# A change to a kernel

A Trainium2 kernel in raw Bass. Each change is traced through the code before it is run; then its result is given, and at the end why.

## The inputs

From the reference program:

~~~python
D_MODEL = 1024
BATCH = 1
SEQ = 256
DEPTH = 1
HEAD_DIM = 64
H_SB = 6
H_MOBA = 5
H_DSA = 5
W_SB = H_SB * HEAD_DIM
W_MOBA = H_MOBA * HEAD_DIM
W_DSA = H_DSA * HEAD_DIM
MOBA_BLOCK = 256
MOBA_TOPK = 3
MOBA_Q_CHUNK = 64
DSA_TOPK_MAX = 256
IDX_HEADS = 8
IDX_DIM = 64
Q_BLOCK = 128
D_FF = -(-8 * D_MODEL // (3 * 256)) * 256
N_BRANCH = 3
D_IN = 3 * W_SB + 3 * W_MOBA + 3 * W_DSA + IDX_HEADS * IDX_DIM + IDX_DIM + IDX_HEADS + N_BRANCH * D_MODEL
RMS_EPS = 1e-6
NEG_BIG = -1e30
ALIBI_HEADS = H_MOBA + H_DSA
kernel_name = "hybrid_sb_moba_dsa_adaln_sandwich"
_drawn_inputs = setup_inputs
def setup_inputs(seed: int = 0) -> dict:
    key = jax.random.key(seed)
    ks = jax.random.split(key, 16)
    nrm = lambda k, shape, s: jax.random.normal(k, shape, jnp.float32) * s
    L, D = DEPTH, D_MODEL
    return {
        "x": nrm(ks[0], (BATCH, SEQ, D), 1.0),
        "c": nrm(ks[1], (BATCH, D), 1.0),
        "w_ada": nrm(ks[2], (L, D, 6 * D), 0.5 * D ** -0.5),
        "b_ada": nrm(ks[3], (L, 6 * D), 0.01),
        "g_pre_mix": 1.0 + nrm(ks[4], (L, D), 0.02),
        "g_post_mix": 1.0 + nrm(ks[5], (L, D), 0.02),
        "w_in": nrm(ks[6], (L, D, D_IN), D ** -0.5),
        "b_gate": nrm(ks[7], (L, N_BRANCH * D), 0.01),
        "w_proj_sb": nrm(ks[8], (L, W_SB, D), W_SB ** -0.5),
        "w_proj_moba": nrm(ks[9], (L, W_MOBA, D), W_MOBA ** -0.5),
        "w_proj_dsa": nrm(ks[10], (L, W_DSA, D), W_DSA ** -0.5),
        "w_o": nrm(ks[11], (L, D, D), D ** -0.5),
        "g_pre_ffn": 1.0 + nrm(ks[12], (L, D), 0.02),
        "g_post_ffn": 1.0 + nrm(ks[13], (L, D), 0.02),
        "w_up": nrm(ks[14], (L, D, 2 * D_FF), D ** -0.5),
        "w_down": nrm(ks[15], (L, D_FF, D), D_FF ** -0.5),
    }
def setup_inputs(seed=0):
    import zlib
    import numpy as np
    out = dict(_drawn_inputs(seed))
    spreads = {}
    factors = {'b_ada': 2.875,
     'g_pre_mix': 2.873,
     'g_post_mix': 8.0,
     'b_gate': 21.505,
     'g_pre_ffn': 22.579,
     'g_post_ffn': 33.176}
    for name, (base, spread) in spreads.items():
        noise = np.random.default_rng([zlib.crc32(name.encode()), seed]).standard_normal(out[name].shape)
        drawn = base * np.exp(spread * noise) if base else spread * noise
        out[name] = __import__('jax').numpy.asarray(drawn.astype(out[name].dtype))
    for name, factor in factors.items():
        out[name] = (out[name] * factor).astype(out[name].dtype)
    return out
~~~

## The kernel

This version passes the check below. Parts that the changes do not touch are left out, as marked.

~~~python
from contextlib import ExitStack
import concourse.bass as bass
from concourse import mybir
F32 = mybir.dt.float32
F32R = mybir.dt.float32r
ALU = mybir.AluOpType
ACT = mybir.ActivationFunctionType
AX_X = mybir.AxisListType.X
P = 128
D = 1024
KC = D // P
S = 256
TT = S // P
HD = 64
H_SB, H_MB, H_DS, H_IX = 6, 5, 5, 8
W_SB, W_MB, W_DS, W_IX = H_SB * HD, H_MB * HD, H_DS * HD, H_IX * HD
FF = 2816
TOPK = min(256, S // 4)
EPS = 1e-6
SCALE = HD ** -0.5
MASKED = -1e30
TAKEN = -3e38
SLOPES = [2.0 ** (-8.0 * (i + 1) / (H_MB + H_DS)) for i in range(H_MB + H_DS)]
CAUSAL = 3 * P
BANK = 512
sizes = [W_SB] * 3 + [W_MB] * 3 + [W_DS] * 3 + [W_IX, HD, H_IX, 3 * D]
offs = [sum(sizes[:i]) for i in range(len(sizes))]
(O_QSB, O_KSB, O_VSB, O_QMB, O_KMB, O_VMB, O_QDS, O_KDS, O_VDS, O_QIX, O_KIX, O_WIX, O_GATE) = offs
T_QIX, T_KIX, T_QMB, T_KMB, T_QSB, T_KSB, T_QDS, T_KDS = 0, 4, 5, 8, 11, 14, 17, 20
V_MB, V_SB, V_DS = 0, W_MB, W_MB + W_SB
GATE_BLOCKS = 3 * D // BANK
MIX_BLOCKS = [(O_KIX, HD + H_IX), (O_QIX, W_IX), (O_QMB, W_MB - HD), (O_KMB - HD, HD + W_MB), (O_VMB, W_MB),
              (O_QSB, W_SB), (O_KSB, W_SB), (O_VSB, W_SB), (O_QDS, W_DS - HD), (O_KDS - HD, HD + W_DS), (O_VDS, W_DS)]
MIX_BLOCKS += [(O_GATE + BANK * i, BANK) for i in range(GATE_BLOCKS)]
KEY_BLOCKS = (3, 9)
N_MIX = len(MIX_BLOCKS)
PROJ_COLS = 256
N_PROJ = D // PROJ_COLS
B_PROJ = N_MIX
B_WO = B_PROJ + N_PROJ
B_FFN = B_WO + 2
FSTEP = 2 * P
N_FFN = FF // FSTEP
def mix_units():
    units = []
    def features(b, tile, cols, base=0):
        for n, c in enumerate(range(0, cols, P)):
            units.append((b, "features", base + c, min(P, cols - c), tile + n))
    def tokens(b, what, base, cols, dest):
        for t in range(TT):
            units.append((b, what, base, cols, (t, dest)))
    def keys(b, tq, tk, cols):
        features(b, tk, cols - HD)
        units.append((b, "last head", cols - HD, P, (tk + cols // P, tq + cols // P)))
# ... lines 55 to 68 left out
UNITS = mix_units()
N_UNITS = len(UNITS)
FIRST_GATE = N_UNITS - 3 * D // P
UNITS_DONE = [max(n for n, u in enumerate(UNITS) if u[0] == b) + 1 for b in range(N_MIX)]
PROJ_DONE = [N_UNITS + 2 * (i + 1) for i in range(N_PROJ)]
WO_DONE = [PROJ_DONE[-1] + 4, PROJ_DONE[-1] + 6]
BLOCK_DONE = UNITS_DONE + PROJ_DONE + WO_DONE
def y_done(t, n):
    return PROJ_DONE[-1] + 3 * t + 2 + n
O_CHUNK = {"mb": [3, 3, 4, 4, 7], "sb": [0, 0, 1, 1, 2, 2], "ds": [5, 5, 6, 6, 8]}
N_OCH = 9
FULL_OCH = 7
BRANCH_CHUNKS = {"sb": [0, 1, 2], "mb": [3, 4, 7], "ds": [5, 6, 8]}
HEADS = [("mb", h, T_QMB, T_KMB, V_MB) for h in range(H_MB)]
HEADS += [("sb", h, T_QSB, T_KSB, V_SB) for h in range(H_SB)]
HEADS += [("ds", h, T_QDS, T_KDS, V_DS) for h in range(H_DS)]
N_HEADS = len(HEADS)
HEAD_START = 13
HEAD_EVERY = 2
SCORES_AT = {HEAD_START + HEAD_EVERY * n: n for n in range(N_HEADS)}
EXP_AT = {u + 1: n for u, n in SCORES_AT.items()}
NORM_AT = {u + 2: n for u, n in SCORES_AT.items()}
SECOND_AT = {u + 3: n for u, n in SCORES_AT.items()}
PAIRS = [(n, n + 1) for n in range(N_HEADS - 1) if HEADS[n][0] == HEADS[n + 1][0] and HEADS[n][1] % 2 == 0]
OUTPUT_AT = {}
# ... lines 94 to 98 left out
TOGETHER_AT = {u: (n, n + 1) if (n, n + 1) in PAIRS else (n,) for u, n in SCORES_AT.items() if (n - 1, n) not in PAIRS}
LOGITS_AT = {5 + h: h for h in range(H_IX)}
LOGIT_PAIR_AT = {5 + 2 * j: j for j in range(H_IX // 2)}
TOPK_ROUNDS = TOPK // 8
ROUND_AT = {25 + r: r for r in range(TOPK_ROUNDS)}
N_SOFT = H_MB + H_DS
SOFT_NO = {n: i for i, n in enumerate(n for n in range(N_HEADS) if HEADS[n][0] != "sb")}
SB_FIRST = H_MB
SB_NO = {n: i for i, n in enumerate(n for n in range(N_HEADS) if HEADS[n][0] == "sb")}
def z_place(n):
    branch, h = HEADS[n][0:2]
    if branch == "mb":
        return 2 + n % 2
    if branch == "sb":
        return 2 + h % 4
    return (5, 4, 2, 3, 2)[h]
Z_BEFORE = {n: max([m for m in range(n) if z_place(m) == z_place(n)], default=None) for n in range(N_HEADS)}
def softs_before(n):
    return sum(1 for m in SOFT_NO if m < n)
def pieces_at():
    plan = {}
    for b in range(N_MIX):
        us = [n for n, u in enumerate(UNITS) if u[0] == b]
        for q in range(4):
            plan.setdefault(us[q * len(us) // 4], []).append((b + 1, q))
    return plan
PIECES_AT = pieces_at()
ADA_COLS = 4 * BANK
ADA_UNIT = [2, 4, 6, 9, 12, 15, 18, 22, 25, 28, 31, 34, 37, 40, 43, 46]
ADA_AT = {u: n for n, u in enumerate(ADA_UNIT)}
SUM_AT = {ADA_UNIT[g * KC - 1] + 2: g for g in (1, 2)}
TURN_AT = {u + 1: g for u, g in SUM_AT.items()}
COLUMNS_AT = {u + 1: g for u, g in TURN_AT.items()}
MERGE_PIECES = [[(1, q) for q in range(4)]]
MERGE_PIECES += [[(f // 2 + 2, 0), (f // 2 + 2, 1)] if f % 2 else [(f // 2 + 1, 2), (f // 2 + 1, 3)] for f in range(1, KC - 1)]
MERGE_PIECES += [[(KC // 2 + 1, q) for q in range(4)]]
SPREADS = [(1, 0, 0), (1, 0, 1), (2, 1, 0), (2, 1, 1)]
VEC_GATE, VEC_ADA, VEC_PRE_MIX, VEC_POST_MIX, VEC_PRE_FFN, VEC_POST_FFN, VEC_END = (
    0, 3 * KC, 9 * KC, 10 * KC, 11 * KC, 12 * KC, 13 * KC)
SIGMOID_FROM = max(EXP_AT) + 4
EARLY_GATES = SIGMOID_FROM - FIRST_GATE
SIGMOID_BATCHES = 3
def raw_uses():
    uses = [("ada", u) for u in range(2)]
    uses += [("block", b) for b in range(B_FFN)]
    return uses
RAW = raw_uses()
N_RAW = len(RAW)
LOADS = {b: 1 for b in range(B_FFN)}
LOADS.update({b: 7 for b in range(B_PROJ, B_WO)})
LOADS.update({b: 2 for b in KEY_BLOCKS})
def raw_arrivals():
    count, out = [0, 0], []
    for r, (kind, b) in enumerate(RAW):
        count[r % 2] += 16 * (1 if kind == "ada" else LOADS[b])
        out.append(count[r % 2])
    return out, count
RAW_ARRIVED, RAW_COUNT = raw_arrivals()
RAW_OF_BLOCK = {b: r for r, (kind, b) in enumerate(RAW) if kind == "block"}
def decoder_layer(nc, x, c, w_ada, b_ada, g_pre_mix, g_post_mix, w_in, b_gate, w_proj_sb,
                  w_proj_moba, w_proj_dsa, w_o, g_pre_ffn, g_post_ffn, w_up, w_down, out):
    ctx = ExitStack()
    with ctx:
        def sb(name, shape, dt=F32, scope=ctx):
            return scope.enter_context(nc.sbuf_tensor(name, shape, dt))
        def sem(name):
            return ctx.enter_context(nc.semaphore(name))
# ... lines 166 to 172 left out
        hx = xn[:, :, :].rearrange("p t (k n) -> p t k n", n=P)
        ada_part = xn[:, :, :].rearrange("p t n -> p (t n)")
        diag = [xn[:, t, D - P:D] for t in range(TT)]
        h32 = xn[:, :, :].rearrange("p t (k n) -> p (t k) n", n=S)
        ident = sb("ident", [P, P])
        ccol = sb("ccol", [P, KC])
        csil = sb("csil", [P, KC])
        crep = sb("crep", [P, KC, 32])
        col = [sb(f"col{g}", [P, 16]) for g in range(3)]
        ssq = sb("ssq", [P, 8, 2])
        var, root_, rinv = (sb(name, [P, 8]) for name in ("var", "root", "rinv"))
        warm = sb("warm", [P, 1])
        mix = ExitStack()
        v = sb("v", [P, TT, D], scope=mix)
        qk = sb("qk", [P, 3 * KC, S], scope=mix)
        gates = qk
        ohi = sb("ohi", [P, N_OCH, S], F32R, scope=mix)
        olo = sb("olo", [P, FULL_OCH, S], F32R, scope=mix)
        acc = sb("acc", [P, ADA_COLS], scope=mix)
        spread = [acc[:, BANK * i:BANK * (i + 1)] for i in range(len(SPREADS))]
        mrow = sb("mrow", [P, BANK], scope=mix)
        wix = sb("wix", [P, TT, H_IX], scope=mix)
        dist = sb("dist", [P, CAUSAL], scope=mix)
        dsel = sb("dsel", [P, CAUSAL], scope=mix)
        tri = sb("tri", [P, P], scope=mix)
# ... lines 198 to 203 left out
        top8 = sb("top8", [P, TT, 8], scope=mix)
        bufa = [sb(f"bufa{i}", [P, CAUSAL], scope=mix) for i in range(2)]
        bufp = [sb(f"bufp{i}", [P, CAUSAL], scope=mix) for i in range(2)]
        buft = [sb(f"buft{i}", [P, CAUSAL], scope=mix) for i in range(2)]
        smax = sb("smax", [P, 2, TT], scope=mix)
        ssum = sb("ssum", [P, 2, TT], scope=mix)
        gp = [[b[:, 0:S] for b in bufs] for bufs in ((bufa[0], bufa[1], bufp[0]), (bufp[1], buft[0], buft[1]))]
        mix.close()
        start = ExitStack()
# ... lines 213 to 223 left out
        psum = ctx.enter_context(nc.psum_tensor("psum", [P, 8, BANK], F32))
        bank = [psum[:, i, :] for i in range(8)]
        B_UNIT, B_Z, B_T, B_ADA, B_O = 0, 2, 4, 5, 6
        B_ROWS = (7, B_ADA, B_T)
        B_Y = ((6, 0), (4, 6))
        B_TURNED = (2, 4)
        ada_in = [sem(f"ada_in{k}") for k in range(KC // 2, KC)]
        part_in = sem("part_in")
        raw_in = [sem(f"raw_in{i}") for i in range(2)]
        down_in = [sem(f"down_in{i}") for i in range(2)]
        pool_step = sem("pool_step")
        x_in, c_in, stored = sem("x_in"), sem("c_in"), sem("stored")
        consts = sem("consts")
        w_hi, w_lo = sem("w_hi"), sem("w_lo")
        units = sem("units")
        unit_read = sem("unit_read")
        gemv = sem("gemv")
        acc_done = sem("acc_done")
        summed = sem("summed")
        m_ready, m_turned = sem("m_ready"), sem("m_turned")
        c_ready = sem("c_ready")
        act_step, dve_step = sem("act_step"), sem("dve_step")
        ss_ready, var_ready, sqrt_ready, xn_ready = sem("ss_ready"), sem("var_ready"), sem("sqrt_ready"), sem("xn_ready")
        x_turned, h_act, h_dve, h_hi, h_lo = sem("x_turned"), sem("h_act"), sem("h_dve"), sem("h_hi"), sem("h_lo")
        wix_turned, wix_ready, dve_scaled = sem("wix_turned"), sem("wix_ready"), sem("dve_scaled")
# ... lines 249 to 270 left out
        def turned(c):
            return bank[(2, 3, 4, 6)[c % 4]][:, S * (c // 4):S * (c // 4 + 1)]
        def block_view(buf, b):
            if b < N_MIX:
                n = MIX_BLOCKS[b][1]
                return buf[:, 0:KC * n].rearrange("p (k n) -> p k n", n=n)
            if b < B_WO:
                return buf[:, 0:N_OCH * PROJ_COLS].rearrange("p (k n) -> p k n", n=PROJ_COLS)
            if b < B_FFN:
                return buf[:, :].rearrange("p (k n) -> p k n", n=D)
            return buf[:, :].rearrange("p (k n) -> p k n", n=BANK)
        def block_parts(b):
            every = slice(None)
            if b == 1:
                return [(P, every, slice(P * q, P * (q + 1))) for q in range(4)]
            if b < N_MIX or b >= B_FFN:
                return [(P, slice(2 * q, 2 * q + 2), every) for q in range(4)]
            if b < B_WO:
                return [(P, slice(0, 3), every), (P, slice(3, 5), every), (P, slice(5, FULL_OCH), every),
                        (P, slice(FULL_OCH, N_OCH), every)]
            return [(P, slice(q, q + 1), every) for q in range(4)]
        def hold(b):
            return BLOCK_DONE[b - 2] if b >= 2 else 0
        @block.sync
        def _(sp):
# ... lines 296 to 344 left out
            def load_step(i, slot, first, third=False):
                view = block_view(raw[slot], B_FFN).rearrange("p k (a n) -> p k a n", a=2)
                if first:
                    sp.wait_ge(w_hi, 4 * (B_WO + 1 + i))
                    sp.wait_ge(w_lo, 4 * (B_WO + 1 + i))
                elif third:
                    sp.wait_ge(up_done, 2)
                else:
                    sp.wait_ge(up_hi, 4 * (i - 2))
                    sp.wait_ge(up_lo, 4 * (i - 2))
                for a in range(2):
                    sp.dma_start(view[:, :, a, :], up_dram[:, :, bass.ds(i * FSTEP + FF * a, FSTEP)]).then_inc(raw_in[slot], 16)
                if first:
                    sp.wait_ge(units, BLOCK_DONE[B_WO - 1])
                    sp.wait_ge(merged, KC)
                else:
                    sp.wait_ge(d_hi, i - 1)
                    sp.wait_ge(d_lo, i - 1)
                sp.dma_start(draw[slot][:, :, :], down_dram[:, bass.ds(2 * i, 2), :]).then_inc(down_in[slot], 16)
            load_step(0, 1, True)
            load_step(1, 0, True)
            load_step(2, 1, False, True)
            with sp.Fori(3, N_FFN - 1, 2) as i:
                load_step(i, 0, False)
                load_step(i + 1, 1, False)
            for t in range(TT):
                for n in range(2):
                    cols = slice(BANK * n, BANK * (n + 1))
                    sp.wait_ge(x_new, 4 + 2 * t + n + 1)
                    sp.dma_start(out_dram[:, t, cols], xt[:, t, cols]).then_inc(stored, 16)
            sp.wait_ge(stored, 16 * 2 * TT)
        @block.gpsimd
        def _(pool):
            pool.memset(ident[:, :], 0.0).then_inc(consts, 1)
            pool.memset(tri[:, :], -1.0).then_inc(consts, 1)
            pool.memset(neg1[:, :], -1.0).then_inc(consts, 1)
            pool.iota(bufa[0][:, 0:P].bitcast(mybir.dt.int32), pattern=[[1, P]], base=0, channel_multiplier=-1).then_inc(consts, 1)
            pool.iota(bufa[0][:, P:CAUSAL].bitcast(mybir.dt.int32), pattern=[[1, 2 * P]], base=-P, channel_multiplier=-1).then_inc(consts, 1)
            pool.wait_ge(consts, 5)
            pool.affine_select(out=ident[:, :], in_=ident[:, :], compare_op=ALU.not_equal, fill=1.0,
                               base=0, pattern=[[-1, P]], channel_multiplier=1).then_inc(consts, 1)
            pool.affine_select(out=tri[:, :], in_=tri[:, :], compare_op=ALU.is_ge, fill=0.0,
                               base=0, pattern=[[-1, P]], channel_multiplier=1).then_inc(consts, 1)
            pool.tensor_copy(dist[:, :], bufa[0][:, :].bitcast(mybir.dt.int32)).then_inc(consts, 1)
            pool.wait_ge(consts, 8)
            for c0 in (0, 2 * P):
                pool.affine_select(out=dist[:, c0:c0 + P], in_=dist[:, c0:c0 + P], compare_op=ALU.is_ge, fill=MASKED,
                                   base=0, pattern=[[-1, P]], channel_multiplier=1).then_inc(consts, 1)
            def load_part(n):
                if n == 0:
                    pool.wait_ge(h_lo, 4)
                else:
                    pool.wait_ge(acc_done, n)
                pool.dma_start(ada_part, ada_dram[:, n % KC, ADA_COLS * (1 + n // KC):ADA_COLS * (2 + n // KC)]).then_inc(part_in, 16)
            load_part(0)
            for u in range(N_UNITS):
                if u == max(LOGITS_AT):
                    pool.wait_ge(score_added, TT * H_IX)
                    for c0 in (0, 2 * P):
# ... lines 404 to 423 left out
            def spread_diag(i):
                g, vector, half = SPREADS[i]
                pool.wait_ge(summed, 3)
                pool.wait_ge(col_ready, g + 1)
                for c in range(4):
                    k = KC * vector + 4 * half + c
                    ins = pool.tensor_scalar(spread[i][:, P * c:P * (c + 1)], ident[:, :], col[g][:, k:k + 1], -1.0, ALU.mult, ALU.mult)
                ins.then_inc(diag_ready, 1)
            for i in range(3):
                spread_diag(i)
            def merge_lo(f):
                pool.wait_ge(m_hi, f + 1)
                pool.tensor_tensor(hlo[:, f, :], h32[:, f, :], hhi[:, f, :].bitcast(F32), ALU.subtract).then_inc(m_lo, 1)
            for f in range(KC):
                g = gp[f % 2]
                pool.wait_ge(gated, 3 * f + 2)
                pool.tensor_tensor(g[0], g[0], g[1], ALU.add).then_inc(pool_step, 1)
                pool.wait_ge(gated, 3 * (f + 1))
                pool.wait_ge(pool_step, f + 1)
                pool.tensor_tensor(h32[:, f, :], g[0], g[2], ALU.add).then_inc(merged, 1)
                if f == 0:
                    spread_diag(3)
# ... lines 446 to 449 left out
        def _(act):
            steps = [0]
            def then(ins):
                steps[0] += 1
                ins.then_inc(act_step, 1)
                act.wait_ge(act_step, steps[0])
            def cut_hi(b, q):
                if q == 0:
                    r = RAW_OF_BLOCK[b]
                    act.wait_ge(raw_in[r % 2], RAW_ARRIVED[r])
                    if b >= 2:
                        act.wait_ge(units, hold(b))
                r = RAW_OF_BLOCK[b]
                p, chunks, cols = block_parts(b)[q]
                act.activation(block_view(whi[b % 2], b)[0:p, chunks, cols], block_view(raw[r % 2], b)[0:p, chunks, cols],
                               ACT.Copy).then_inc(w_hi, 1)
            def square_sum(j, n, src, squares):
                act.activation(squares, src, ACT.Square, accum_out=ssq[:, j, n:n + 1]).then_inc(ss_ready, 1)
            def root(j):
                act.wait_ge(var_ready, j + 1)
                act.activation(root_[:, j:j + 1], var[:, j:j + 1], ACT.Sqrt).then_inc(sqrt_ready, 1)
            def load_roots():
                act.activation(warm[:, :], csil[:, 0:1], ACT.Sqrt, scale=0.0, bias=1.0)
            def modulate(t):
                j = TT + t
                act.wait_ge(x_turned, 2 * j + 1)
                act.wait_ge(col_ready, 3)
                for c in range(4):
                    ins = act.activation(hx[:, t, c, :], bank[B_TURNED[t]][:, P * c:P * (c + 1)], ACT.Identity,
                                         bias=col[1][:, 8 + c:9 + c], scale=col[2][:, c:c + 1])
                ins.then_inc(h_act, 1)
            def cut_h(t):
                j, tokens = TT + t, slice(P * t, P * (t + 1))
                for half, ready in enumerate((h_act, h_dve)):
                    act.wait_ge(ready, 4 + t + 1)
                    act.activation(hhi[:, 4 * half:4 * half + 4, tokens], hx[:, t, 4 * half:4 * half + 4, :],
                                   ACT.Copy).then_inc(h_hi, 1)
            def take_unit(u):
                b, what, c0, n, dest = UNITS[u]
                src = bank[B_UNIT + u % 2]
                act.wait_ge(units, u + 1)
                if what == "index keys and weights":
                    act.activation(qk[0:HD, dest, :], src[0:HD, 0:S], ACT.Copy)
                    act.activation(qk[HD:2 * HD, dest, :], src[0:HD, 0:S], ACT.Copy)
                    ins = act.activation(wixt[HD:n, :], src[HD:n, 0:S], ACT.Copy)
                elif what == "features":
                    scale = SCALE if T_QSB <= dest < T_KSB else 1.0
                    ins = act.activation(qk[0:n, dest, :], src[0:n, 0:S], ACT.Copy, scale=scale)
                elif what == "last head":
                    for part in range(2):
                        ins = act.activation(qk[0:HD, dest[part], :], src[HD * part:HD * (part + 1), 0:S], ACT.Copy)
                elif what == "values":
                    ins = act.activation(v[:, dest[0], dest[1]:dest[1] + n], src[:, 0:n], ACT.Copy)
                else:
                    if u == FIRST_GATE:
                        act.wait_ge(vec_ready, 1)
                    ins = act.activation(gates[:, dest, :], src[:, 0:S], ACT.Sigmoid if u >= SIGMOID_FROM else ACT.Identity,
                                         bias=vecs[:, VEC_GATE + dest:VEC_GATE + dest + 1])
                ins.then_inc(unit_read, 1)
            act.wait_ge(c_in, 16)
            act.activation(csil[:, :], ccol[:, :], ACT.Silu).then_inc(c_ready, 1)
            act.wait_ge(c_ready, 1)
            load_roots()
            act.wait_ge(x_in, 16 * TT)
            for t in range(TT):
                for n in range(2):
                    cols = slice(BANK * n, BANK * (n + 1))
                    square_sum(t, n, xt[:, t, cols], xn[:, t, cols])
            for t in range(TT):
                root(t)
            act.preload_act_table_set("natural_log_exp_and_others")
            for q in range(4):
# ... lines 522 to 524 left out
            for pair in range(4):
                c = 2 * pair
                act.activation(h32[:, c, :], turned(c), ACT.Identity, bias=col[0][:, c:c + 1],
                               scale=col[0][:, 8 + c:9 + c]).then_inc(h_act, 1)
                act.wait_ge(h_act, pair + 1)
                act.wait_ge(h_dve, pair + 1)
                act.activation(hhi[:, 2 * pair:2 * pair + 2, :], h32[:, 2 * pair:2 * pair + 2, :], ACT.Copy).then_inc(h_hi, 1)
            for u in range(N_UNITS):
                for b, q in PIECES_AT.get(u, []):
                    cut_hi(b, q)
                if u in EXP_AT and EXP_AT[u] in SB_NO:
# ... lines 536 to 539 left out
                    z = bank[z_place(n)][:, 0:CAUSAL]
                    e = bufa[n % 2][:, :]
                    if n >= 2:
                        act.wait_ge(sp_ready if n - 2 in SB_NO else p_ready, (SB_NO[n - 2] + 1) if n - 2 in SB_NO else SOFT_NO[n - 2] + 1)
# ... lines 544 to 567 left out
                for n in OUTPUT_AT.get(u, ()):
                    p0, ch = HD * (HEADS[n][1] % 2), O_CHUNK[HEADS[n][0]][HEADS[n][1]]
                    act.wait_ge(o_ready, n + 1)
                    act.activation(ohi[p0:p0 + HD, ch, :], bank[B_O + n % 2][p0:p0 + HD, 0:S], ACT.Copy).then_inc(o_hi, 1)
                if u in SECOND_AT:
                    n = SECOND_AT[u]
# ... lines 574 to 578 left out
                    else:
                        act.wait_ge(p_turned, SOFT_NO[n] + 1)
                        act.activation(buft[n % 2][:, :], bank[B_T][:, 0:CAUSAL], ACT.Copy).then_inc(pt_ready, 1)
                if SIGMOID_FROM <= u < SIGMOID_FROM + SIGMOID_BATCHES:
                    i = u - SIGMOID_FROM
# ... lines 584 to 587 left out
            for f in range(KC):
# ... lines 589 to 591 left out
                act.wait_ge(units, N_UNITS)
                act.activation(hhi[:, f, :], h32[:, f, :], ACT.Copy).then_inc(m_hi, 1)
                if 1 <= f <= len(SPREADS):
                    g, _, half = SPREADS[f - 1]
                    act.wait_ge(m_spread, f)
                    act.activation(gb[g][:, BANK * half:BANK * (half + 1)], bank[6 + half][:, :], ACT.Copy).then_inc(gb_ready, 1)
            load_roots()
            def cut_up_hi(i, slot, q, first=False):
                if q == 0:
                    act.wait_ge(raw_in[slot], RAW_COUNT[slot] + 16 * (i + 1 + slot))
                    if first:
                        act.wait_ge(units, BLOCK_DONE[B_WO + 1])
                    else:
                        act.wait_ge(up_done, 2 * (i - 1))
                act.activation(block_view(whi[slot], B_FFN)[:, 2 * q:2 * q + 2, :],
                               block_view(raw[slot], B_FFN)[:, 2 * q:2 * q + 2, :], ACT.Copy).then_inc(up_hi, 1)
            def cut_down_hi(i, slot, first=False):
                act.wait_ge(down_in[slot], 8 * (i + 1 + slot))
                if not first:
                    act.wait_ge(down_done, i - 1)
                act.activation(dhi[slot][:, :, :], draw[slot][:, :, :], ACT.Copy).then_inc(d_hi, 1)
            def norm_y(k, t):
                j = 2 + 2 * t if k == 0 else 6 + t
                for n in range(2):
                    if k == 0:
                        act.wait_ge(units, y_done(t, n))
                    else:
                        act.wait_ge(down_done, N_FFN - 2 + 2 * t + n + 1)
                    square_sum(j, n, bank[B_Y[k][t] + n][:, :], squares[n])
                    if k == 0 and t == 1 and n == 0:
                        modulate(0)
                root(j)
            def norm_new_x(t):
                for n in range(2):
                    act.wait_ge(x_new, 2 * t + n + 1)
                    square_sum(3 + 2 * t, n, xt[:, t, BANK * n:BANK * (n + 1)], squares[n])
                root(3 + 2 * t)
# ... lines 629 to 636 left out
            def silu_tile(i, slot, j):
                act.wait_ge(up_done, 2 * i + j + 1)
                act.activation(fsil[slot][:, j, :], bank[2 * (1 - slot) + j][:, 0:S], ACT.Silu).then_inc(silu_done, 1)
            def f_part(i, slot, j):
                act.wait_ge(f_ready, 2 * i + j + 1)
                act.activation(fhi[slot][:, j, :], fsil[slot][:, j, :], ACT.Copy).then_inc(f_hi, 1)
            def step(i, slot, first, last):
                if not last:
# ... lines 645 to 667 left out
        def _(dve):
            steps = [0]
            def then(ins):
                steps[0] += 1
                ins.then_inc(dve_step, 1)
                dve.wait_ge(dve_step, steps[0])
            def cut_lo(b, q):
                dve.wait_ge(w_hi, 4 * b + q + 1)
                r = RAW_OF_BLOCK[b]
                p, chunks, cols = block_parts(b)[q]
                dve.tensor_tensor(block_view(wlo[b % 2], b)[0:p, chunks, cols], block_view(raw[r % 2], b)[0:p, chunks, cols],
                                  block_view(whi[b % 2], b)[0:p, chunks, cols].bitcast(F32), ALU.subtract).then_inc(w_lo, 1)
            def inverse_root(j, meanwhile=lambda: None):
                v, r, t = var[:, j:j + 1], rinv[:, j:j + 1], root_[:, j:j + 1]
                dve.wait_ge(ss_ready, 2 * j + 1)
                then(dve.tensor_scalar(v, ssq[:, j, 0:1], 1.0 / D, EPS, ALU.mult, ALU.add))
                dve.wait_ge(ss_ready, 2 * j + 2)
                dve.scalar_tensor_tensor(v, ssq[:, j, 1:2], 1.0 / D, v, ALU.mult, ALU.add).then_inc(var_ready, 1)
                meanwhile()
                dve.wait_ge(sqrt_ready, j + 1)
                then(dve.reciprocal(r, t))
                then(dve.tensor_scalar(t, v, r, r, ALU.mult, ALU.mult))
                then(dve.tensor_scalar(t, t, -0.5, 1.5, ALU.mult, ALU.add))
                then(dve.tensor_scalar(r, r, t, None, ALU.mult))
            def spread_root(j, t):
                dve.tensor_scalar(diag[t], ident[:, :], rinv[:, j:j + 1], None, ALU.mult).then_inc(xn_ready, 1)
            def modulate(t):
                j = TT + t
                dve.wait_ge(x_turned, 2 * j + 2)
                for c in range(4, 8):
                    ins = dve.tensor_scalar(hx[:, t, c, :], bank[B_TURNED[t] + 1][:, P * (c - 4):P * (c - 3)], col[2][:, c:c + 1],
                                            col[1][:, 8 + c:9 + c], ALU.mult, ALU.add)
                ins.then_inc(h_dve, 1)
            def cut_h(t):
                j, tokens = TT + t, slice(P * t, P * (t + 1))
                for half in range(2):
                    dve.wait_ge(h_hi, 2 * j + half + 1)
                    dve.tensor_tensor(hlo[:, 4 * half:4 * half + 4, tokens], hx[:, t, 4 * half:4 * half + 4, :],
                                      hhi[:, 4 * half:4 * half + 4, tokens].bitcast(F32), ALU.subtract).then_inc(h_lo, 1)
            def columns(g):
# ... lines 708 to 710 left out
                turned_sums = bank[B_ROWS[g]][:, :].rearrange("p (c j r) -> p j c r", c=4, j=4)[:, :, :, 0]
                then(dve.tensor_tensor(m.rearrange("p (j c) -> p j c", j=4), vecs[:, bias:bias + 2 * KC].rearrange("p (j c) -> p j c", j=4),
                                       turned_sums, ALU.add if g == 0 else ALU.subtract))
                if g == 0:
                    ins = dve.scalar_tensor_tensor(second, second, 1.0, vecs[:, VEC_PRE_MIX:VEC_PRE_MIX + KC], ALU.add, ALU.mult)
                elif g == 1:
                    ins = dve.tensor_tensor(first, first, vecs[:, VEC_POST_MIX:VEC_POST_MIX + KC], ALU.mult)
                else:
                    then(dve.scalar_tensor_tensor(first, first, 1.0, vecs[:, VEC_PRE_FFN:VEC_PRE_FFN + KC], ALU.add, ALU.mult))
                    ins = dve.tensor_tensor(second, second, vecs[:, VEC_POST_FFN:VEC_POST_FFN + KC], ALU.mult)
                then(ins)
                dve.sem_inc(col_ready, 1)
            def accumulate(n):
                k = n % KC
                dve.wait_ge(part_in, 16 * (n + 1))
                if n == 0:
                    ins = dve.tensor_scalar(acc[:, :], ada_part, csil[:, 0:1], None, ALU.mult)
                elif k == 0:
                    dve.wait_ge(summed, n // KC + 1)
                    ins = dve.tensor_scalar(acc[:, :], ada_part, csil[:, 0:1], None, ALU.mult)
                else:
                    dve.wait_ge(acc_done, n)
                    ins = dve.scalar_tensor_tensor(acc[:, :], ada_part, csil[:, k:k + 1], acc[:, :], ALU.mult, ALU.add)
                ins.then_inc(acc_done, 1)
            def rows(g):
                dve.wait_ge(summed, g + 1)
                dve.tensor_copy(mrow[:, :], bank[B_ADA][:, :]).then_inc(m_ready, 1)
            dve.wait_ge(c_ready, 1)
            dve.tensor_copy(crep[:, :, :], csil[:, :, None].to_broadcast([P, KC, 32])).then_inc(c_ready, 1)
            for t in range(TT):
                inverse_root(t)
            dve.wait_ge(consts, 7)
            for t in range(TT):
                spread_root(t, t)
            dve.wait_ge(vec_turned, 1)
            then(dve.tensor_copy(vecs[:, :], bank[0][:, 0:VEC_END]))
            dve.sem_inc(vec_ready, 1)
            rows(0)
            for q in range(4):
                cut_lo(0, q)
            columns(0)
            dve.wait_ge(x_turned, 2 * TT)
            def odd_chunk(pair):
                c = 2 * pair + 1
                dve.tensor_scalar(h32[:, c, :], turned(c), col[0][:, 8 + c:9 + c], col[0][:, c:c + 1],
                                  ALU.mult, ALU.add).then_inc(h_dve, 1)
            odd_chunk(0)
            for pair in range(4):
# ... lines 759 to 761 left out
                dve.tensor_tensor(hlo[:, 2 * pair:2 * pair + 2, :], h32[:, 2 * pair:2 * pair + 2, :],
                                  hhi[:, 2 * pair:2 * pair + 2, :].bitcast(F32), ALU.subtract).then_inc(h_lo, 1)
            def reach(n):
                return dsel if HEADS[n][0] == "ds" else dist
            for u in range(N_UNITS):
                for b, q in PIECES_AT.get(u, []):
# ... lines 768 to 791 left out
                if u in NORM_AT and NORM_AT[u] in SOFT_NO:
                    n = NORM_AT[u]
                    i = SOFT_NO[n]
                    dve.wait_ge(exp_ready, i + 1)
                    then(dve.reciprocal(ssum[:, n % 2, :], ssum[:, n % 2, :]))
                    for t, (c0, c1) in enumerate(((0, P), (P, CAUSAL))):
                        ins = dve.tensor_scalar(bufp[n % 2][:, c0:c1], bufp[n % 2][:, c0:c1], ssum[:, n % 2, t:t + 1], None, ALU.mult)
                    ins.then_inc(p_ready, 1)
                if u in EXP_AT and EXP_AT[u] in SB_NO:
# ... lines 801 to 804 left out
                    if n >= 2:
                        if n - 2 in SB_NO:
                            dve.wait_ge(sums, SB_NO[n - 2] + 1)
                        else:
                            dve.wait_ge(p_turned, SOFT_NO[n - 2] + 1)
                    dve.scalar_tensor_tensor(bufp[n % 2][:, :], z, 0.0, bufa[n % 2][:, :], ALU.max, ALU.add).then_inc(sp_ready, 1)
                if u in SCORES_AT and SCORES_AT[u] in SOFT_NO:
                    n = SCORES_AT[u]
                    branch, h = HEADS[n][0:2]
                    z = bank[z_place(n)][:, 0:CAUSAL]
                    i = SOFT_NO[n]
                    slope = SLOPES[2 * h + (branch == "ds")]
                    dve.wait_ge(z_ready, n + 1)
                    if n == 0:
                        dve.wait_ge(consts, 10)
                    then(dve.scalar_tensor_tensor(bufa[n % 2][:, :], z, SCALE / slope, reach(n)[:, :], ALU.mult, ALU.add))
                    for t, (c0, c1) in enumerate(((0, P), (P, CAUSAL))):
                        ins = dve.reduce_max(smax[:, n % 2, t:t + 1], bufa[n % 2][:, c0:c1], AX_X)
                    then(ins)
                    dve.tensor_scalar(smax[:, n % 2, :], smax[:, n % 2, :], -slope, None, ALU.mult).then_inc(max_ready, 1)
                if u in ROUND_AT:
                    r = ROUND_AT[u]
                    src = score if r == 0 else work
                    if r == 0:
                        dve.wait_ge(score_masked, 2)
                    halves = ((0, 0, P), (1, P, CAUSAL))
                    for t, c0, c1 in halves:
                        ins = dve.max(top8[:, t, :], src[:, c0:c1])
                    then(ins)
                    for t, c0, c1 in halves:
                        ins = dve.match_replace(work[:, c0:c1], top8[:, t, :], src[:, c0:c1], TAKEN)
                    then(ins)
                    if r == TOPK_ROUNDS - 1:
                        then(dve.tensor_tensor(work[:, :], work[:, :], score[:, :], ALU.not_equal))
                        then(dve.tensor_scalar(work[:, :], work[:, :], -MASKED, MASKED, ALU.mult, ALU.add))
                        dve.wait_ge(consts, 10)
                        then(dve.tensor_tensor(dsel[:, :], work[:, :], dist[:, :], ALU.add))
                if u in ADA_AT:
                    accumulate(ADA_AT[u])
# ... lines 844 to 847 left out
            def merge_tile(f):
                if f == 0:
                    dve.wait_ge(sig_ready, SIGMOID_BATCHES)
                    dve.wait_ge(unit_read, N_UNITS)
                dve.wait_ge(units, N_UNITS + f + 1)
                if f >= 2:
                    dve.wait_ge(merged, f - 1)
                for br in range(3):
                    dve.tensor_tensor(gp[f % 2][br], bank[2 * br + 1 - f % 2][:, 0:S], gates[:, KC * br + f, :], ALU.mult).then_inc(gated, 1)
            for f in range(KC):
                if f:
# ... lines 859 to 863 left out
            def add_residual(k, t):
                j = 2 + 2 * t if k == 0 else 6 + t
                halves = [slice(BANK * n, BANK * (n + 1)) for n in range(2)]
                def gain(n):
                    dve.wait_ge(ss_ready, 2 * j + n + 1)
                    ins = dve.tensor_tensor(xn[:, t, halves[n]], bank[B_Y[k][t] + n][:, :], gb[k + 1][:, halves[n]], ALU.mult)
                    ins.then_inc(dve_scaled, 1)
# ... lines 871 to 876 left out
                for n in range(2):
                    dve.wait_ge(dve_scaled, 2 * (2 * k + t) + n + 1)
                    dve.scalar_tensor_tensor(xt[:, t, halves[n]], xn[:, t, halves[n]], rinv[:, j:j + 1], xt[:, t, halves[n]],
                                             ALU.mult, ALU.add).then_inc(x_new, 1)
            def cut_up_lo(i, slot, q):
                dve.wait_ge(up_hi, 4 * (i - 1) + q + 1)
                dve.tensor_tensor(block_view(wlo[slot], B_FFN)[:, 2 * q:2 * q + 2, :], block_view(raw[slot], B_FFN)[:, 2 * q:2 * q + 2, :],
                                  block_view(whi[slot], B_FFN)[:, 2 * q:2 * q + 2, :].bitcast(F32), ALU.subtract).then_inc(up_lo, 1)
            def cut_down_lo(i, slot):
                dve.wait_ge(d_hi, i + 1)
                dve.tensor_tensor(dlo[slot][:, :, :], draw[slot][:, :, :], dhi[slot][:, :, :].bitcast(F32), ALU.subtract).then_inc(d_lo, 1)
# ... lines 888 to 894 left out
            def f_tile(i, slot, j):
                dve.wait_ge(silu_done, 2 * i + j + 1)
                dve.tensor_tensor(fsil[slot][:, j, :], bank[2 * (1 - slot) + j][:, S:2 * S], fsil[slot][:, j, :], ALU.mult).then_inc(f_ready, 1)
            def f_rest(i, slot, j):
                dve.wait_ge(f_hi, 2 * i + j + 1)
                dve.tensor_tensor(flo[slot][:, j, :], fsil[slot][:, j, :], fhi[slot][:, j, :].bitcast(F32), ALU.subtract).then_inc(f_lo, 1)
# ... lines 901 to 924 left out
        def _(pe):
            def three(dst, a, b, first, last):
                pe.matmul(dst, a[0], b[0], start=first, stop=False)
                pe.matmul(dst, a[0], b[1], start=False, stop=False)
                return pe.matmul(dst, a[1], b[0], start=False, stop=last)
            def product(k, w):
                for j in range(4):
                    mm = pe.matmul(bank[B_ADA][32 * j:32 * j + 32, :], crep[:, k, :], w[:, BANK * j:BANK * (j + 1)],
                                   start=k == 0, stop=k == KC - 1, tile_position=(0, 32 * j))
                return mm
# ... lines 935 to 947 left out
            def sum_acc(g):
                pe.wait_ge(acc_done, g * KC)
                if g == 1:
                    pe.wait_ge(wix_ready, 1)
                else:
                    pe.wait_ge(col_ready, 2)
                for j in range(4):
                    mm = pe.matmul(bank[B_ADA][32 * j:32 * j + 32, :], neg1[:, 0:32], acc[:, BANK * j:BANK * (j + 1)],
                                   start=True, stop=True, tile_position=(0, 32 * j))
                mm.then_inc(summed, 1)
            def turn_rows(g):
                pe.wait_ge(m_ready, g + 1)
                if g == 2:
                    pe.wait_ge(pt_ready, N_SOFT)
                for n in range(4):
                    mm = pe.transpose(bank[B_ROWS[g]][:, P * n:P * (n + 1)], mrow[:, P * n:P * (n + 1)], ident[:, :])
                mm.then_inc(m_turned, 1)
            def spread_gain(i):
                pe.wait_ge(diag_ready, i + 1)
                if i == 0:
                    pe.wait_ge(o_lo, N_HEADS)
                elif i >= 2:
                    pe.wait_ge(gb_ready, i - 1)
                pe.matmul(bank[6 + SPREADS[i][2]][:, :], neg1[:, :], spread[i], start=True, stop=True).then_inc(m_spread, 1)
            def turn_x(k, t):
                pe.wait_ge(xn_ready, 2 * k + t + 1)
                for half in range(2):
                    for c in range(4 * half, 4 * half + 4):
                        if k == 0:
                            dst = turned(c)[:, P * t:P * (t + 1)]
                        else:
                            dst = bank[B_TURNED[t] + half][:, P * (c % 4):P * (c % 4 + 1)]
                        mm = pe.matmul(dst, xt[:, t, P * c:P * (c + 1)], diag[t], start=True, stop=True)
                    mm.then_inc(x_turned, 1)
# ... lines 982 to 1004 left out
            def query_major(heads, done):
                for dst, q, k, p0 in heads:
                    pe.matmul(dst[:, 0:P], q[p0:p0 + HD, 0:P], k[p0:p0 + HD, 0:P], start=True, stop=True)
                for dst, q, k, p0 in heads:
                    pe.matmul(dst[:, P:CAUSAL], q[p0:p0 + HD, P:S], k[p0:p0 + HD, :], start=True, stop=True).then_inc(done, 1)
            def key_major(heads, done):
                for dst, q, k, p0 in heads:
                    pe.matmul(dst[:, 0:S], k[p0:p0 + HD, 0:P], q[p0:p0 + HD, :], start=True, stop=False, skip_group_check=True)
                for dst, q, k, p0 in heads:
                    pe.matmul(dst[:, S:CAUSAL], k[p0:p0 + HD, P:S], q[p0:p0 + HD, P:S], start=False, stop=True,
                              skip_group_check=True).then_inc(done, 1)
# ... lines 1016 to 1051 left out
            def output(heads):
# ... lines 1053 to 1059 left out
                for keys in range(2):
                    for n in heads:
# ... lines 1062 to 1066 left out
                        else:
                            pe.matmul(dst[:, P:S], v[:, 1, cols], a[:, S:CAUSAL], start=False, stop=True,
                                      skip_group_check=True).then_inc(o_ready, 1)
            pe.wait_ge(consts, 10)
            pe.wait_ge(c_ready, 2)
            pe.wait_ge(vec_in, 16 * 6)
# ... lines 1073 to 1134 left out
            def out_part(t, half, n, kk):
                b, k = B_WO + half, 4 * half + kk
                return three(bank[B_Y[0][t] + n][:, :], [x[:, k, P * t:P * (t + 1)] for x in (hhi, hlo)],
                             [block_view(x[b % 2], b)[:, kk, BANK * n:BANK * (n + 1)] for x in (whi, wlo)],
                             k == 0, k == KC - 1)
# ... lines 1140 to 1161 left out
            def first_up(t, j):
                w = block_view(raw[1], B_FFN)
                for a in range(2):
                    for k in range(KC):
                        if j == 0 and a == 0 and k == 0:
                            pe.wait_ge(h_act, 4 + t + 1)
                        if j == 0 and a == 0 and k == KC // 2:
                            pe.wait_ge(h_dve, 4 + t + 1)
                        mm = pe.matmul(bank[j][:, S * a + P * t:S * a + P * (t + 1)],
                                       w[:, k, FSTEP * a + P * j:FSTEP * a + P * (j + 1)], hx[:, t, k, :],
                                       start=k == 0, stop=k == KC - 1)
                return mm
# ... lines 1174 to 1198 left out
            def down_part(i, slot, t, n, first, last):
                for j in range(2):
                    mm = three(bank[B_Y[1][t] + n][:, :], [x[:, j, P * t:P * (t + 1)] for x in (fhi[slot], flo[slot])],
                               [x[slot][:, j, BANK * n:BANK * (n + 1)] for x in (dhi, dlo)],
                               first and j == 0, last and j == 1)
                return mm
            def down_ready(i):
                pe.wait_ge(d_hi, i + 1)
                pe.wait_ge(d_lo, i + 1)
                pe.wait_ge(f_lo, 2 * (i + 1))
            def down(i, slot, first):
                down_ready(i)
                for t in range(TT):
                    for n in range(2):
                        mm = down_part(i, slot, t, n, first, False)
                mm.then_inc(down_done, 1)
# ... lines 1215 to 1230 left out
_INS = ["x", "c", "w_ada", "b_ada", "g_pre_mix", "g_post_mix", "w_in", "b_gate", "w_proj_sb", "w_proj_moba",
        "w_proj_dsa", "w_o", "g_pre_ffn", "g_post_ffn", "w_up", "w_down"]
_OUTS = [((1, S, D), "float32")]
def kernel(**inputs):
# ... lines 1235 to 1240 left out
    for name in _INS:
        a = _np.ascontiguousarray(inputs[name])
        arrays[f"in_{name}_dram"] = a
        args.append(nc.dram_tensor(f"in_{name}_dram", a.shape, _mybir.dt.from_np(a.dtype), kind="ExternalInput").ap())
    for i, (shape, dtype) in enumerate(_OUTS):
        dt = _mybir.dt.from_np(_np.dtype(dtype))
        args.append(nc.dram_tensor(f"out_{i}_dram", shape, dt, kind="ExternalOutput").ap())
# ... lines 1248 to 1251 left out
~~~

## The check

Each version is built for the chip and then run in the instruction-level simulator with its race detector on. The run must end, and the outputs must be finite and agree with the reference within bounds. A version can fail by a data race, a semaphore race, a deadlock, NaN or inf, wrong values, a read of memory that it has not written, or a refusal by the build. The simulator fills memory that was never written with NaN and refuses most reads of bytes that still belong to an earlier tile. The race detector takes semaphore waits and drains, with what follows from them, as order. Queue order serves between TensorE's matmuls and transposes, except in the row-tile case below; on another engine it does not order a compute instruction's write after an earlier compute instruction's read, whatever the distance. It also counts as data races, when nothing orders them, two engines on one PSUM bank and 32-partition quadrant, reads included; two matmuls from different row tiles of one tiling mode into one bank and quadrant; and two Pool instructions in which different Q7 cores both read or both write the same 16 partitions, the cores being counted from each operand's start partition. A wait on an engine's compute instruction covers its earlier compute instructions. Most reads of SBUF or PSUM bytes last written under another tensor's name are refused, padding included.

## Change 1, to the kernel above

~~~diff
--- before.py
+++ after.py
@@ -20,6 +20,7 @@
 SCALE = HD ** -0.5
 MASKED = -1e30
 TAKEN = -3e38
+LOWEST = -3.4e38
 SLOPES = [2.0 ** (-8.0 * (i + 1) / (H_MB + H_DS)) for i in range(H_MB + H_DS)]
 CAUSAL = 3 * P
 BANK = 512
@@ -182,6 +183,7 @@
         ssq = sb("ssq", [P, 8, 2])
         var, root_, rinv = (sb(name, [P, 8]) for name in ("var", "root", "rinv"))
         warm = sb("warm", [P, 1])
+        qscale = sb("qscale", [P, 6])
         mix = ExitStack()
         v = sb("v", [P, TT, D], scope=mix)
         qk = sb("qk", [P, 3 * KC, S], scope=mix)
@@ -233,7 +235,7 @@
         down_in = [sem(f"down_in{i}") for i in range(2)]
         pool_step = sem("pool_step")
         x_in, c_in, stored = sem("x_in"), sem("c_in"), sem("stored")
-        consts = sem("consts")
+        consts, qscale_set = sem("consts"), sem("qscale_set")
         w_hi, w_lo = sem("w_hi"), sem("w_lo")
         units = sem("units")
         unit_read = sem("unit_read")
@@ -494,10 +496,14 @@
                     ins = act.activation(wixt[HD:n, :], src[HD:n, 0:S], ACT.Copy)
                 elif what == "features":
                     scale = SCALE if T_QSB <= dest < T_KSB else 1.0
+                    if T_QMB <= dest < T_KMB:
+                        scale = qscale[0:n, dest - T_QMB:dest - T_QMB + 1]
+                    elif T_QDS <= dest < T_KDS:
+                        scale = qscale[0:n, 3 + dest - T_QDS:4 + dest - T_QDS]
                     ins = act.activation(qk[0:n, dest, :], src[0:n, 0:S], ACT.Copy, scale=scale)
                 elif what == "last head":
-                    for part in range(2):
-                        ins = act.activation(qk[0:HD, dest[part], :], src[HD * part:HD * (part + 1), 0:S], ACT.Copy)
+                    for part, scale in enumerate((1.0, SCALE / SLOPES[8 + (dest[1] >= T_QDS)])):
+                        ins = act.activation(qk[0:HD, dest[part], :], src[HD * part:HD * (part + 1), 0:S], ACT.Copy, scale=scale)
                 elif what == "values":
                     ins = act.activation(v[:, dest[0], dest[1]:dest[1] + n], src[:, 0:n], ACT.Copy)
                 else:
@@ -506,6 +512,7 @@
                     ins = act.activation(gates[:, dest, :], src[:, 0:S], ACT.Sigmoid if u >= SIGMOID_FROM else ACT.Identity,
                                          bias=vecs[:, VEC_GATE + dest:VEC_GATE + dest + 1])
                 ins.then_inc(unit_read, 1)
+            act.wait_ge(qscale_set, 1)
             act.wait_ge(c_in, 16)
             act.activation(csil[:, :], ccol[:, :], ACT.Silu).then_inc(c_ready, 1)
             act.wait_ge(c_ready, 1)
@@ -735,6 +742,10 @@
             def rows(g):
                 dve.wait_ge(summed, g + 1)
                 dve.tensor_copy(mrow[:, :], bank[B_ADA][:, :]).then_inc(m_ready, 1)
+            for i, (h, ds) in enumerate((h, ds) for ds in (0, 1) for h in (0, 2, 4)):
+                for odd in range(2 if h < 4 else 1):
+                    ins = dve.memset(qscale[HD * odd:HD * (odd + 1), i:i + 1], SCALE / SLOPES[2 * (h + odd) + ds])
+            ins.then_inc(qscale_set, 1)
             dve.wait_ge(c_ready, 1)
             dve.tensor_copy(crep[:, :, :], csil[:, :, None].to_broadcast([P, KC, 32])).then_inc(c_ready, 1)
             for t in range(TT):
@@ -817,9 +828,9 @@
                     dve.wait_ge(z_ready, n + 1)
                     if n == 0:
                         dve.wait_ge(consts, 10)
-                    then(dve.scalar_tensor_tensor(bufa[n % 2][:, :], z, SCALE / slope, reach(n)[:, :], ALU.mult, ALU.add))
                     for t, (c0, c1) in enumerate(((0, P), (P, CAUSAL))):
-                        ins = dve.reduce_max(smax[:, n % 2, t:t + 1], bufa[n % 2][:, c0:c1], AX_X)
+                        ins = dve.tensor_tensor_reduce(bufa[n % 2][:, c0:c1], z[:, c0:c1], reach(n)[:, c0:c1], 1.0, LOWEST,
+                                                       ALU.add, ALU.max, smax[:, n % 2, t:t + 1])
                     then(ins)
                     dve.tensor_scalar(smax[:, n % 2, :], smax[:, n % 2, :], -slope, None, ALU.mult).then_inc(max_ready, 1)
                 if u in ROUND_AT:
~~~

### Trace

1. The hunks in order.
- `LOWEST = -3.4e38`, a new constant.
- `qscale = sb("qscale", [P, 6])`, a new SBUF tensor in the outer scope, 24 bytes per partition.
- Semaphore `qscale_set` is added.
- `take_unit`, "features": query tiles of mb (5 to 7) and ds (17 to 19) take a `[n, 1]` scale operand.
- `take_unit`, "last head": part 0 takes scale 1.0 and part 1 takes `SCALE / SLOPES[...]`.
- ACT starts with `act.wait_ge(qscale_set, 1)`.
- DVE starts with memsets of `qscale`, the last one incrementing `qscale_set`.
- DVE scores: one `then(scalar_tensor_tensor)` and two `reduce_max` become two `tensor_tensor_reduce`, writing `bufa[n % 2]` and `smax[:, n % 2, t]`.

2. Constant and space. fp32 reaches down to about -3.4028e38, so -3.4e38 is finite and does not round to -inf. `qscale` adds 24 bytes and lies outside the `mix` scope, so nothing in `mix` or `start` aliases it. The SBUF total cannot be formed, because allocation lines are left out. One more semaphore is small against the 256 on the core, of which some are reserved.

3. Which `qscale` elements are written? The generator runs ds = 0 with h = 0, 2, 4 (i = 0, 1, 2), then ds = 1 with h = 0, 2, 4 (i = 3, 4, 5).
- i = 0: partitions 0:64 get SCALE/SLOPES[0], 64:128 get SCALE/SLOPES[2].
- i = 1: SLOPES[4] and SLOPES[6].
- i = 2: `range(1)`, so partitions 0:64 only, SLOPES[8].
- i = 3: SLOPES[1] and SLOPES[3]; i = 4: SLOPES[5] and SLOPES[7]; i = 5: 0:64 only, SLOPES[9].

Partitions 64:128 of columns 2 and 5 stay unwritten. Does anything read them? MIX_BLOCKS gives `(O_QMB, W_MB - HD)` = 256 columns, hence n = 128 at tiles 5 and 6, reading columns 0 and 1. `(O_QDS, W_DS - HD)` gives tiles 17 and 18, reading columns 3 and 4 through `3 + dest - T_QDS`. Tiles 7 and 19 come only from "last head", which uses an immediate. The unwritten halves have no reader.

4. Do the factors match the heads? The scores use `slope = SLOPES[2 * h + (branch == "ds")]`. For mb head 1 that is SLOPES[2], held in the odd half of column 0. For mb head 3 it is SLOPES[6], odd half of column 1. For ds head 2 it is SLOPES[5], even half of column 4. Feature tile base + c has 64 columns per head, so head h sits at tile h // 2, partition 64 * (h % 2). The factors agree.

5. "last head". `keys` passes `(tk + cols // P, tq + cols // P)`, and cols = 320 gives + 2. For mb dest is (10, 7), for ds (22, 19). `enumerate((1.0, SCALE / SLOPES[8 + (dest[1] >= T_QDS)]))` gives part 0, the key tile, 1.0 and part 1, the query tile, the factor. 7 >= 17 is false, so SLOPES[8]; 19 >= 17 is true, so SLOPES[9]. Both equal `2 * 4 + ds`. KEY_BLOCKS is (3, 9), the mb and ds blocks, so no sb query passes here. Should key features be scaled by mistake? Tile 8 fails `dest < T_KMB`, and tile 20 fails `dest < T_KDS`. Sb query tiles 11 to 13 fall in neither range and keep SCALE. Index tiles 0 to 3 keep 1.0.

6. Operand legality on ACT. The scale is an fp32 `[n, 1]` SBUF operand starting at partition 0, as are the PSUM source `src[0:n]` and output `qk[0:n]`. The Trainium skill on ScalarE's Activation LUTs says scale and bias may be immediates or per-partition pointer operands, and lists copy among the operations. The range `qscale[0:n, dest - T_QMB:dest - T_QMB + 1]` is one column.

7. Order of `qscale`. DVE's nine-plus memsets (2+2+1+2+2+1 = 10) have no wait ahead of them and touch disjoint bytes. The last, i = 5 with odd = 0, raises `qscale_set` to 1. A wait on it covers the earlier nine. ACT waits at its start, before any `take_unit`. DVE's first wait, `c_ready`, comes after the increment, so no cycle arises. One increment and one waiter leave no semaphore ambiguity.

8. The mathematics. Before, bufa = z * SCALE/slope + reach. Now q carries SCALE/slope, so z does, and bufa = z + reach. The later `-slope` on `smax` and the exp over `bufa` keep their meaning. Magnitudes reach 0.125 * 256 = 32 times the raw score, just as in the old `bufa`. One extra fp32 rounding per q element is negligible. Could another reader of scaled q suffer? The printed consumers are the head scores; the index logits use T_QIX. The `scores` body is left out, but HEADS names T_QMB and T_QDS only there.

9. The new DVE instruction. Arguments run out, in0, in1, 1.0, LOWEST, add, max, `smax` column: (z + reach) * 1.0, then max from LOWEST. Shapes for t = 0: [128,128] for all three; for t = 1: z[:, 128:384], reach[:, 128:384], bufa[:, 128:384], 256 wide. Only z is in PSUM, within the one-PSUM-input limit for VectorE. The outputs are SBUF, all starting at partition 0. Every row has its diagonal key unmasked, so the maximum is a real score above LOWEST. The Trainium skill does not say this builder call's argument order; each value has a sensible place in the order used.

10. The removed `then`. It ordered the old `bufa` write before `reduce_max`; that read is gone. It also separated earlier DVE work from the `smax` write. Does the new first write of `smax[:, n % 2, 0]` follow the previous use of that slot? Take n = 2 at u = 17. Head 0's `tensor_scalar(smax...)` ran at u = 13 and gave `max_ready`, which the exp needs. At u = 15 NORM does `dve.wait_ge(exp_ready, 1)` and then a `then(reciprocal)`, which covers the earlier DVE instruction. For n = 11 the last soft head of odd parity is 3, at u = 19, normed at 21, well before u = 35. For n = 15, head 13 at u = 39 is normed at 41, before 43. The `then(reciprocal)` wait closes it each time.

11. `bufa` as a first write: it stands at the same program point as the removed instruction. For n = 11, DVE's sb read of `bufa[1]` for head 9 is at u = 32; DVE `then`s of `SCORES_AT`/rounds fall in between: ROUND_AT covers 25 to 32, and in iteration 32 the rounds come after the EXP branch, with `then(ins)`. For n = 12 (u = 37), head 10's read at u = 34 precedes head 11's `then(ins)` at u = 35. At n = 0, `consts` 10 orders the Pool use of `bufa[0]`.

12. After the pair, `then(ins)` waits for the second reduce and hence the first, before `tensor_scalar(smax)` reads both columns. `max_ready` follows, so ACT's reads of `bufa` and `smax`, and any release of the z bank through it, are covered. The `steps` counter is counted at build time and stays consistent.

13. Forecast. No fault was found. The riskiest new access is the `smax` write without the former `then` ahead of it, closed by `dve.wait_ge(exp_ready, i + 1)` and `then(dve.reciprocal(...))` of the earlier head. What remains is the legality of the new call and the SBUF total that cannot be formed. The version should pass.

Verdict before the run: it passes the check (chance of passing: 87 in 100).

### Result

The version passed the check. It also gave the right result on a Trainium2 chip.

## Why change 1 passed

A near version failed with a data race:

~~~text
RaceCondition: Serialization hazard (Pool instruction with Q7 core 0 writing SBUF partitions 64-79 then Pool instruction with Q7 core 4 writing SBUF partitions 64-79): the earlier instruction is Pool instruction #13 and engine Pool is only synchronized with Pool instructions through #4 when the current instruction issues; two Q7 cores both reading, or both writing, the same 16 SBUF partitions at the same time can corrupt data and hang the Pool engine (seen on trn2 hardware). Make the Pool engine wait for the earlier instruction's completion before it issues the current one.
Earlier instruction:
[cut]
~~~

From that version to this one:

~~~diff
--- before.py
+++ after.py
@@ -378,8 +378,4 @@
         @block.gpsimd
         def _(pool):
-            for i, (h, ds) in enumerate((h, ds) for ds in (0, 1) for h in (0, 2, 4)):
-                for odd in range(2 if h < 4 else 1):
-                    ins = pool.memset(qscale[HD * odd:HD * (odd + 1), i:i + 1], SCALE / SLOPES[2 * (h + odd) + ds])
-            ins.then_inc(qscale_set, 1)
             pool.memset(ident[:, :], 0.0).then_inc(consts, 1)
             pool.memset(tri[:, :], -1.0).then_inc(consts, 1)
@@ -747,4 +743,8 @@
                 dve.wait_ge(summed, g + 1)
                 dve.tensor_copy(mrow[:, :], bank[B_ADA][:, :]).then_inc(m_ready, 1)
+            for i, (h, ds) in enumerate((h, ds) for ds in (0, 1) for h in (0, 2, 4)):
+                for odd in range(2 if h < 4 else 1):
+                    ins = dve.memset(qscale[HD * odd:HD * (odd + 1), i:i + 1], SCALE / SLOPES[2 * (h + odd) + ds])
+            ins.then_inc(qscale_set, 1)
             dve.wait_ge(c_ready, 1)
             dve.tensor_copy(crep[:, :, :], csil[:, :, None].to_broadcast([P, KC, 32])).then_inc(c_ready, 1)
~~~

The delicate place is who fills `qscale`. Four of its ten writes start at partition 64, for example `qscale[HD * odd:HD * (odd + 1), i:i + 1]` with `odd` = 1. In the near version these were Pool memsets. The check states the rule that decides the case, and the message applies it: Q7 cores are counted from the operand's start, so core 0 writes partitions 64-79 there, while core 4 writes them in a full-height instruction. Two Pool instructions in which different cores both read or both write the same 16 partitions need a wait that covers the earlier instruction or an explicit drain between them.

The message's second instruction is cut. The pair is likely the last `odd` = 1 memset and `pool.memset(ident[:, :], 0.0)`. That memset is ninth of ten; with Pool synchronized through #4, counting from #5 makes it #13. The increment on the last memset, `qscale_set`, is awaited only by ACT, never by Pool.

Here `dve.memset(qscale[...])` writes the bytes. VectorE has no Q7 cores, and the ten regions are disjoint. `ins.then_inc(qscale_set, 1)` with `act.wait_ge(qscale_set, 1)` orders all of them before the scale reads. The unwritten upper halves of columns 2 and 5 have no reader, since the last heads take an immediate.

In the scores, the fused reduce lost its preceding `then`, but `dve.wait_ge(exp_ready, i + 1)` and `then(dve.reciprocal(...))` of the earlier head order the reuse of `smax`.

The trace in hindsight. The forecast was right. Step 7 decided it: ten disjoint VectorE memsets, one increment, one ACT wait, placed before any blocking DVE wait. Steps 3 to 5 close the values and the unwritten halves, step 10 the `smax` reuse. Step 9 is false in one sentence: in the ds rows `dsel` leaves unmasked only the top 64 keys by index score, and the diagonal key need not be among them. Its conclusion holds, because each row still keeps at least one selected causal key, and even a masked score near -1e30 lies above `LOWEST`. Step 5 rests on left-out lines for `cols = 320`, inferred from the tile layout, and step 8 on `scores`, which is left out. Step 9 guessed the argument order of `tensor_tensor_reduce`; the result settles that doubt, along with the build's acceptance of the call and the SBUF space left open in step 2. The trace did not remark that the same memsets on Pool would race.

To carry over. When small constants are written to partition slices that do not start at 0, check which engine writes them: on Pool, count the Q7 cores from each operand's start partition and look for a wait or an explicit drain between the write and any other Pool instruction, neighbouring or not, in which a different core writes the same partitions.
